# A change to a kernel

A Trainium2 kernel in raw Bass. Each change is traced through the code before it is run; then its result is given, and at the end why.

## The inputs

From the reference program:

~~~python
D_MODEL = 1024
BATCH = 1
SEQ = 256
DEPTH = 2
HEAD_DIM = 64
EPS = 1e-6
N_BRANCH = 3
CONV_WIDTH = D_MODEL
CONV_KERNEL = 31
RET_HEADS = 4
RET_QK_DIM = D_MODEL // RET_HEADS
RET_V_DIM = 2 * RET_QK_DIM
RET_CHUNK = 128
RET_THETA = 10000.0
ATTN_HEADS = D_MODEL // HEAD_DIM
ATTN_KV_HEADS = 4
ATTN_WINDOW = 128
ATTN_BLOCK = 128
ROPE_THETA = 500000.0
ROPE_DIM = HEAD_DIM // 4
IN_SPLITS = (
    2 * CONV_WIDTH,
    CONV_WIDTH,
    RET_HEADS * RET_QK_DIM,
    RET_HEADS * RET_QK_DIM,
    RET_HEADS * RET_V_DIM,
    RET_HEADS * RET_V_DIM,
    ATTN_HEADS * HEAD_DIM,
    ATTN_KV_HEADS * HEAD_DIM,
    ATTN_KV_HEADS * HEAD_DIM,
    ATTN_HEADS * HEAD_DIM,
    N_BRANCH * D_MODEL,
)
IN_WIDTH = sum(IN_SPLITS)
DEPTH_2 = 1
GRID_W = 64
CTX_LEN = 256
MIX_WIDTH = D_MODEL
RWKV_WIDTH = MIX_WIDTH // 2
HEAD_SIZE = 64
RWKV_HEADS = RWKV_WIDTH // HEAD_SIZE
FNET_WIDTH = MIX_WIDTH - RWKV_WIDTH
FNET_GROUPS = 8
FNET_GROUP_W = FNET_WIDTH // FNET_GROUPS
N_DIR = 2
def setup_inputs(seed=0):
    out = dict(first_inputs(seed))
    for name, value in second_inputs(seed + 1).items():
        if name != "x":
            out[name + "_2"] = value
    return out
def setup_inputs(seed=0):
    import zlib
    import numpy as np
    out = dict(_drawn_inputs(seed))
    spreads = {}
    factors = {'conv_b': 4.675,
     'conv_ln_g': 6.711,
     'conv_ln_b': 8.0,
     'q_norm_g': 8.0,
     'k_norm_g': 8.0,
     'attn_sink': 8.0,
     'b_ada_2': 3.519,
     'w2_decay_2': 8.0,
     'a0_2': 3.234,
     'a2_iclr_2': 4.086,
     'r_k_2': 7.064,
     'k_k_2': 4.815,
     'k_a_2': 4.4,
     'gn_g_2': 8.0,
     'gn_b_2': 31.885,
     'b_fno_2': 27.397,
     'b_router_2': 28.086,
     'b1_2': 27.611,
     'b2_2': 8.0,
     'ln2_b_2': 2.806}
    for name, (base, spread) in spreads.items():
        noise = np.random.default_rng([zlib.crc32(name.encode()), seed]).standard_normal(out[name].shape)
        drawn = base * np.exp(spread * noise) if base else spread * noise
        out[name] = __import__('jax').numpy.asarray(drawn.astype(out[name].dtype))
    for name, factor in factors.items():
        out[name] = (out[name] * factor).astype(out[name].dtype)
    return out
~~~

## The kernel

This version passes the check below. Parts that the changes do not touch are left out, as marked.

~~~python
from contextlib import ExitStack
import numpy as np
import concourse.bass as bass
from concourse import mybir
ALU = mybir.AluOpType
ACT = mybir.ActivationFunctionType
F32 = mybir.dt.float32
AX_X = mybir.AxisListType.X
P = 128
D = 1024
DC = D // P
T = 256
TC = T // P
DEPTH = 2
# ... lines 15 to 17 left out
class Signal:
    def __init__(self, ctx, nc, name, per=0, unit=1, base=0):
        self.sem = None if nc is None else ctx.enter_context(nc.semaphore(name))
        self.name, self.per, self.unit, self.base, self.n = name, per, unit, base, 0
    def at(self, turn, n):
        return self.base + n * self.unit + (0 if turn is None else turn * (self.per * self.unit))
    def now(self, turn):
        return self.at(turn, self.n)
    def one(self):
        self.n += 1
        return self.unit
def follow(before, marks, per):
    after = Signal(None, None, before.name, per, before.unit, before.base + marks * before.unit)
    after.sem = before.sem
    return after
CONST = {}
CONST_WIDTH = 0
for _name, _width in (("ones", P), ("ident", P), ("blk64", P), ("perm", P), ("dup", 2 * P), ("cosR", T), ("sinR", T),
                      ("cosA", T), ("sinA", T), ("ahead", TC * T), ("behind", TC * T), ("window", TC * T), ("pick", 2)):
    CONST[_name] = (CONST_WIDTH, CONST_WIDTH + _width)
    CONST_WIDTH += _width
SHARED_CONST = CONST["perm"][0]
def hybrid_constants():
    c = np.zeros((P, CONST_WIDTH), np.float32)
# ... lines 42 to 83 left out
PAR = {}
PAR_WIDTH = 0
for _name, _width in (("norm_g", DC), ("b_gate", 3 * DC), ("conv_b", DC), ("ln_g", DC), ("ln_b", DC),
                      ("dw", DC * TAPS), ("decay", 2 * RET_HEADS), ("qg", 1), ("kg", 1), ("sink", ATTN_HEADS)):
    PAR[_name] = PAR_WIDTH
    PAR_WIDTH += _width
def hybrid_parameters(norm_g, b_gate, conv_b, conv_ln_g, conv_ln_b, conv_dw, ret_decay, q_norm_g, k_norm_g, attn_sink):
    def down(a):
        return np.swapaxes(a.reshape(DEPTH, -1, P), 1, 2)
    def every(a):
        return np.broadcast_to(a.reshape(DEPTH, 1, -1), (DEPTH, P, a.size // DEPTH))
    taps = conv_dw.reshape(DEPTH, TAPS, DC, P).transpose(0, 3, 2, 1).reshape(DEPTH, P, DC * TAPS)
# ... lines 96 to 108 left out
PLACE = {what: n for n, what in enumerate(SEQUENCE)}
Z_PAIRS = 2 * Z_UNITS
Y_PAIRS = 16
PROJ_BANKS = 3
# ... lines 113 to 119 stand in the diff
        ("conv_y", 1), ("rot_ready", 2), ("ret_scores", 4), ("ret_weighed", 4), ("ret_o", 4), ("ret_o_out", 4),
        ("ret_mean", 1), ("ret_centred", 4), ("ret_var", 4), ("ret_y", 4),
        ("qk_squared", 5), ("qk_sum", 5), ("qk_normed", 5), ("qk_swapped", 5), ("qk_ready", 5),
        ("ada_done", 2 * ADA), ("ada_row", ADA), ("mod_part", ADA), ("cond_ready", 0),
        ("k_twice", 2), ("k_ready", 2), ("att_scores", 8), ("att_shift", 16), ("att_exp", 16), ("att_p", 16),
        ("att_turned", 16), ("att_pt", 16), ("att_o", 8), ("att_y", 8), ("mix_ready", 3), ("merged", 1),
    ):
        g[name] = Signal(ctx, nc, name, per, *more)
    g["par_in"] = Signal(ctx, nc, "par_in", 1, 16)
    g["landed"] = [Signal(ctx, nc, f"landed{i}", LAYER_UNITS // RING, 16) for i in range(RING)]
def hybrid_memory(ctx, nc, g):
    def sb(name, shape):
        g[name] = ctx.enter_context(nc.sbuf_tensor(name, [P] + shape, F32))
# ... lines 133 to 135 left out
    sb("a_buf", [DC, T])
    sb("ro", [2 * DC, T])
    sb("v_pad", [DC, T + 2 * PAD])
    sb("weighed", [2, TC, T])
# ... lines 140 to 146 stand in the diff
    sb("b_buf", [DC, T])
    sb("c_gate", [DC, T])
    sb("rq", [DC, T])
    sb("rv", [TC, 2 * D])
    sb("decays", [RET_HEADS, TC * T])
    sb("lam", [2 * RET_HEADS])
    sb("rows", [3, T])
    sb("small", [2, 8])
    sb("eps", [1])
# ... lines 156 to 164 left out
def hybrid_tensor(pe, nc, g, l):
# ... lines 166 to 174 left out
    def ada(i):
# ... lines 176 to 178 left out
        for k in range(2):
            for q in range(4):
                mm = nc.tensor.matmul(g["bank"][4][32 * q:32 * q + 32, :, :].rearrange("p a b -> p (a b)"),
                                      g["cond"][:, 2 * q + k, :], w[:, 2 * q + k, :], start=(k == 0), stop=(k == 1))
# ... lines 183 to 191 left out
    def bank_of(p):
        before = p - PROJ_BANKS
        if 0 <= before < Z_PAIRS:
            pe.wait_ge(g["z_out"].sem, g["z_out"].at(l, before + 1))
        elif before >= Z_PAIRS:
            pe.wait_ge(g["y_out"].sem, g["y_out"].at(l, before - Z_PAIRS + 1))
# ... lines 198 to 200 left out
            mm = nc.tensor.matmul(out, lhsT, rhs(c), start=(c == 0), stop=(c == n - 1))
        return mm
    def features(p, w, col, rhs=None, last=None):
        out = bank_of(p)
# ... lines 205 to 210 stand in the diff
    def z_unit(u):
        w = slot(u)
        features(2 * u, w, 0).then_inc(g["z_done"].sem, g["z_done"].one())
        features(2 * u + 1, w, 2 * P).then_inc(g["z_done"].sem, g["z_done"].one())
# ... lines 215 to 234 left out
    for c in range(DC):
        if c % 2 == 0:
            pe.wait_ge(g["x_squared"].sem, g["x_squared"].at(l, c // 2 + 1))
        mm = nc.tensor.matmul(stat[0], ones, g["b_buf"][:, c, :], start=(c == 0), stop=(c == DC - 1))
# ... lines 239 to 248 stand in the diff
            v_unit(u)
        if u in ADA_BEFORE:
            ada_turn(ADA_BEFORE[u])
    pe.wait_ge(g["conv_folded"].sem, g["conv_folded"].at(l, 1))
# ... lines 253 to 409 left out
    for i in range(4):
        if l == DEPTH - 1 and i % 2 == 0:
            norm_sum(pe, nc, g["next"], 0, i // 2)
        mm = y_pair(Z_PAIRS + 8 + i, [Z_UNITS + 6 + i // 2], (i % 2) * 2 * P, g["ao"])
    pe.wait_ge(g["merged"].sem, g["merged"].at(l, 1))
# ... lines 415 to 438 stand in the diff
    def ada_take(i):
        act.wait_ge(g["ada_done"].sem, g["ada_done"].at(l, 2 * i + 1))
        nc.scalar.activation(g["weighed"][:, 0], g["bank"][4][:, :, :], ACT.Copy).then_inc(
# ... lines 442 to 444 left out
    places += [(g["c_gate"][:, 2 * i:2 * i + 2, :], ACT.Silu) for i in range(4)]
# ... lines 446 to 448 left out
    places += [(g["r_gate"][:, 2 * i:2 * i + 2, :], ACT.Silu) for i in range(6)]
# ... lines 450 to 454 left out
    root(rows[:, 1, :], stat[1], D, "conv_root")
    act.wait_ge(g["conv_normed"].sem, g["conv_normed"].at(l, 1))
    for c in range(DC):
        ins = nc.scalar.activation(g["a_buf"][:, c, :], g["a_buf"][:, c, :], ACT.Silu,
                                   bias=par[:, PAR["ln_b"] + c:PAR["ln_b"] + c + 1],
                                   scale=par[:, PAR["ln_g"] + c:PAR["ln_g"] + c + 1])
    ins.then_inc(g["conv_silu"].sem, g["conv_silu"].one())
    for i in range(6, 8):
        take(28 + i, g["r_gate"][:, 2 * i:2 * i + 2, :], ACT.Silu)
# ... lines 464 to 468 left out
    def ret_root(h):
# ... lines 470 to 472 left out
        root(rows[:, 2, :], stat[1], RET_V, "ret_root")
    for h in range(4):
        take(36 + h, g["aq"][:, 2 * h:2 * h + 2, :], ACT.Copy)
        if h >= 2:
            ret_root(h - 2)
        ret_take(h)
    take(40, g["ak"][:, :, :], ACT.Copy)
    ret_root(2)
    take(41, g["av"][:, :, :], ACT.Copy)
    ret_root(3)
    def mix_take(p):
        act.wait_ge(g["z_done"].sem, g["z_done"].at(l, p + 1))
        i = 2 * (p - 2 * MIX)
        for j in range(2):
            b = PAR["b_gate"] + i + j
            ins = nc.scalar.activation(g["mix"][(i + j) // DC][:, (i + j) % DC, :], g["bank"][p % PROJ_BANKS][:, j, :],
                                       ACT.Identity, bias=par[:, b:b + 1])
        ins.then_inc(g["z_out"].sem, g["z_out"].one())
    for n in range(5):
# ... lines 492 to 501 left out
        root(g["prob"][:, 0], g["bank"][4][:, :, :], HEAD_DIM, "qk_root")
        if n < 4:
            take(42 + n, g["a_gate"][:, 2 * n:2 * n + 2, :], ACT.Silu)
# ... lines 505 to 512 left out
    for c in range(DC):
        for s in range(2):
            h = 2 * c + s
            act.wait_ge(g["att_shift"].sem, g["att_shift"].at(l, h + 1))
            for i in range(TC):
                nc.scalar.activation(g["prob"][:, s, i, :], g["prob"][:, s, i, :], ACT.Exp, bias=g["small"][:, s, i:i + 1],
                                     accum_out=g["small"][:, s, 4 + i:5 + i])
            nc.scalar.activation(g["small"][:, s, 2:4], g["small"][:, s, 2:4], ACT.Exp).then_inc(
# ... lines 521 to 532 left out
        if c == 5:
            act.wait_ge(g["z_out"].sem, g["z_out"].at(l, Z_PAIRS))
            for b in range(3):
                nc.scalar.activation(g["mix"][b], g["mix"][b], ACT.Sigmoid).then_inc(
# ... lines 537 to 545 stand in the diff
        both = g[name][:, :, :].rearrange("p (h s) t -> p h s t", s=2)
        x1, x2 = both[:, :, 0, :], both[:, :, 1, :]
        pool.wait_ge(g["z_out"].sem, g["z_out"].at(l, 16 + 4 * n))
        nc.gpsimd.tensor_tensor(s1, x2, sin, ALU.mult)
        nc.gpsimd.tensor_tensor(s2, x1, sin, ALU.mult).then_inc(g["pool_step"].sem, g["pool_step"].one())
        pool.wait_ge(g["pool_step"].sem, g["pool_step"].now(l))
        nc.gpsimd.tensor_tensor(x1, x1, cos, ALU.mult)
        nc.gpsimd.tensor_tensor(x2, x2, cos, ALU.mult).then_inc(g["pool_step"].sem, g["pool_step"].one())
        pool.wait_ge(g["pool_step"].sem, g["pool_step"].now(l))
        nc.gpsimd.tensor_tensor(x1, x1, s1, ALU.subtract)
        ins = nc.gpsimd.tensor_tensor(x2, x2, s2, ALU.add)
# ... lines 557 to 559 left out
def hybrid_vector(dve, nc, g, l):
    def mod_take(i):
        dve.wait_ge(g["ada_done"].sem, g["ada_done"].at(l, 2 * i + 2))
        at = l * (4 * ADA) + 4 * i
# ... lines 564 to 570 stand in the diff
    def inverse(row, root, n):
        dve.wait_ge(g[root].sem, g[root].at(l, n))
        nc.vector.reciprocal(row, row).then_inc(g["dve_step"].sem, g["dve_step"].one())
# ... lines 574 to 585 stand in the diff
        ins = nc.vector.tensor_scalar(dec[:, h, :], g["c"]("ahead"), g["lam"][:, h:h + 1], None, ALU.mult)
    ins.then_inc(g["dve_step"].sem, g["dve_step"].one())
    dve.wait_ge(g["dve_step"].sem, g["dve_step"].now(l))
    for h in range(RET_HEADS):
        ins = nc.vector.scalar_tensor_tensor(out=dec[:, h, :], in0=g["c"]("behind"), scalar=g["lam"][:, 4 + h:5 + h],
# ... lines 591 to 598 left out
        g["dve_step"].sem, g["dve_step"].one())
    dve.wait_ge(g["dve_step"].sem, g["dve_step"].now(l))
    for t in range(TAPS):
        for c in range(DC):
            w = par[:, PAR["dw"] + c * TAPS + t:PAR["dw"] + c * TAPS + t + 1]
            if t == 0:
                ins = nc.vector.tensor_scalar(y[:, c, :], v[:, c, 0:T], w, par[:, PAR["conv_b"] + c:PAR["conv_b"] + c + 1],
# ... lines 606 to 616 left out
        g["dve_step"].sem, g["dve_step"].one())
    dve.wait_ge(g["dve_step"].sem, g["dve_step"].now(l))
# ... lines 619 to 621 left out
    nc.vector.tensor_scalar(rows[:, 0, :], stat[0], 1.0 / D, None, ALU.mult).then_inc(
        g["dve_step"].sem, g["dve_step"].one())
    dve.wait_ge(g["dve_step"].sem, g["dve_step"].now(l))
    nc.vector.tensor_tensor(y[:, :, :], y[:, :, :], over(rows[:, 0, :], DC), ALU.subtract).then_inc(
        g["dve_step"].sem, g["dve_step"].one())
    dve.wait_ge(g["dve_step"].sem, g["dve_step"].now(l))
    nc.vector.tensor_tensor(fold[:, :, :], y[:, :, :], y[:, :, :], ALU.mult).then_inc(
        g["dve_step"].sem, g["dve_step"].one())
    dve.wait_ge(g["dve_step"].sem, g["dve_step"].now(l))
    nc.vector.tensor_tensor(fold[:, 0:4, :], fold[:, 0:4, :], fold[:, 4:8, :], ALU.add).then_inc(
        g["dve_step"].sem, g["dve_step"].one())
    dve.wait_ge(g["dve_step"].sem, g["dve_step"].now(l))
# ... lines 634 to 636 left out
    inverse(rows[:, 1, :], "conv_root", 1)
    nc.vector.tensor_tensor(y[:, :, :], y[:, :, :], over(rows[:, 1, :], DC), ALU.mult).then_inc(
# ... lines 639 to 649 left out
    def centre_values():
        dve.wait_ge(g["z_out"].sem, g["z_out"].at(l, 28))
        heads = g["rv"][:, :, :].rearrange("p t (h v) -> p (t h) v", v=RET_V)
        means = g["small"][:, :, :].rearrange("p a b -> p (a b)")[:, 0:TC * RET_HEADS]
        nc.vector.tensor_reduce(means, heads, AX_X, ALU.add).then_inc(g["dve_step"].sem, g["dve_step"].one())
        dve.wait_ge(g["dve_step"].sem, g["dve_step"].now(l))
        nc.vector.tensor_scalar(means, means, 1.0 / RET_V, None, ALU.mult).then_inc(g["dve_step"].sem, g["dve_step"].one())
        dve.wait_ge(g["dve_step"].sem, g["dve_step"].now(l))
# ... lines 658 to 664 left out
        nc.vector.tensor_tensor(sq, o, o, ALU.mult).then_inc(g["dve_step"].sem, g["dve_step"].one())
        dve.wait_ge(g["dve_step"].sem, g["dve_step"].now(l))
        nc.vector.tensor_tensor(sq[:, 0:2, :], sq[:, 0:2, :], sq[:, 2:4, :], ALU.add).then_inc(
            g["ret_centred"].sem, g["ret_centred"].one())
    def ret_norm(h):
        o = g["ro"][:, 4 * h:4 * h + 4, :]
        inverse(rows[:, 2, :], "ret_root", h + 1)
        nc.vector.tensor_tensor(o, o, over(rows[:, 2, :], 4), ALU.mult).then_inc(g["dve_step"].sem, g["dve_step"].one())
        dve.wait_ge(g["dve_step"].sem, g["dve_step"].now(l))
# ... lines 674 to 691 left out
    for n in range(5):
# ... lines 693 to 695 left out
        inverse(two, "qk_root", n + 1)
        gain = PAR["kg" if n == 4 else "qg"]
        nc.vector.scalar_tensor_tensor(out=src, in0=src, scalar=par[:, gain:gain + 1], in1=two,
# ... lines 699 to 702 left out
            g["dve_step"].sem, g["dve_step"].one())
        dve.wait_ge(g["dve_step"].sem, g["dve_step"].now(l))
        nc.vector.tensor_tensor(src, src, turned, ALU.add).then_inc(g["qk_ready"].sem, g["qk_ready"].one())
    def att_shift(h):
# ... lines 707 to 712 left out
        sink = par[:, PAR["sink"] + h:PAR["sink"] + h + 1]
# ... lines 714 to 716 left out
                                       op0=ALU.mult, op1=ALU.add).then_inc(g["dve_step"].sem, g["dve_step"].one())
        dve.wait_ge(g["dve_step"].sem, g["dve_step"].now(l))
        nc.vector.tensor_reduce(sm[:, s, 6:8], g["prob"][:, s], AX_X, ALU.max).then_inc(
            g["dve_step"].sem, g["dve_step"].one())
        dve.wait_ge(g["dve_step"].sem, g["dve_step"].now(l))
        nc.vector.tensor_scalar(sm[:, s, 0:2], sm[:, s, 6:8], sink, -1.0, ALU.max, ALU.mult).then_inc(
            g["dve_step"].sem, g["dve_step"].one())
        dve.wait_ge(g["dve_step"].sem, g["dve_step"].now(l))
        nc.vector.tensor_scalar(sm[:, s, 2:4], sm[:, s, 0:2], sink, None, ALU.add).then_inc(
            g["att_shift"].sem, g["att_shift"].one())
    def att_norm(h):
        dve.wait_ge(g["att_exp"].sem, g["att_exp"].at(l, h + 1))
        s = h % 2
        nc.vector.tensor_tensor(sm[:, s, 4:6], sm[:, s, 4:6], sm[:, s, 2:4], ALU.add).then_inc(
            g["dve_step"].sem, g["dve_step"].one())
        dve.wait_ge(g["dve_step"].sem, g["dve_step"].now(l))
        nc.vector.reciprocal(sm[:, s, 4:6], sm[:, s, 4:6]).then_inc(g["dve_step"].sem, g["dve_step"].one())
        dve.wait_ge(g["dve_step"].sem, g["dve_step"].now(l))
        for i in range(TC):
            ins = nc.vector.tensor_scalar(g["prob"][:, s, i, :], g["prob"][:, s, i, :], sm[:, s, 4 + i:5 + i], None, ALU.mult)
# ... lines 737 to 743 left out
    def y_take(i, b):
        dve.wait_ge(g["y_done"].sem, g["y_done"].at(l, 4 * b + i + 1))
        bank = g["bank"][(Z_PAIRS + 4 * b + i) % PROJ_BANKS][:, :, :]
        if b == 0:
            nc.vector.tensor_tensor(merged[:, 2 * i:2 * i + 2, :], bank, g["mix"][0][:, 2 * i:2 * i + 2, :], ALU.mult).then_inc(
                g["y_out"].sem, g["y_out"].one())
            return
        nc.vector.tensor_tensor(spare[:, 2 * i:2 * i + 2, :], bank, g["mix"][b][:, 2 * i:2 * i + 2, :], ALU.mult).then_inc(
            g["y_out"].sem, g["y_out"].one())
        dve.wait_ge(g["y_out"].sem, g["y_out"].at(l, 4 * b + i + 1))
        ins = nc.vector.tensor_tensor(merged[:, 2 * i:2 * i + 2, :], merged[:, 2 * i:2 * i + 2, :],
                                      spare[:, 2 * i:2 * i + 2, :], ALU.add)
# ... lines 756 to 758 left out
            ins.then_inc(g["dve_step"].sem, g["dve_step"].one())
            dve.wait_ge(g["dve_step"].sem, g["dve_step"].now(l))
# ... lines 761 to 777 left out
    last = l == DEPTH - 1
# ... lines 779 to 791 left out
    for i in range(4):
        dve.wait_ge(g["y_done"].sem, g["y_done"].at(l, 12 + i + 1))
        nc.vector.tensor_tensor(xT[:, 2 * i:2 * i + 2, :], xT[:, 2 * i:2 * i + 2, :],
                                g["bank"][(Z_PAIRS + 12 + i) % PROJ_BANKS][:, :, :], ALU.add).then_inc(
            g["y_out"].sem, g["y_out"].one())
    dve.wait_ge(g["y_out"].sem, g["y_out"].at(l, Y_PAIRS))
def hybrid_loads(sp, nc, g, l):
    for n, (kind, u) in enumerate(SEQUENCE):
        if n < RING:
            sp.wait_ge(g["y_done"].sem, 1 + l * (Y_PAIRS - 2 * (RING - 1 - n)))
        else:
            was, v = SEQUENCE[n - RING]
            if was == "ada":
                sp.wait_ge(g["ada_done"].sem, g["ada_done"].at(l, 2 * v + 1))
            elif v < Z_UNITS:
                sp.wait_ge(g["z_done"].sem, g["z_done"].at(l, 2 * (v + 1)))
            else:
                sp.wait_ge(g["y_done"].sem, g["y_done"].at(l, OUT_Y[v - Z_UNITS]))
        if kind == "ada":
            src = g["w_ada"][:, :, bass.ds(l * (ADA * UNIT) + u * UNIT, UNIT)]
        elif u < Z_UNITS:
            src = g["w_in"][bass.ds(l, 1), :, u * UNIT:(u + 1) * UNIT]
        else:
            name, i = next((x, u - Z_UNITS - a) for x, a, b in OUT_UNITS if a <= u - Z_UNITS < b)
            row, col = (D * (i % 2), UNIT * (i // 2)) if name == "w_ret_out" else (0, UNIT * i)
# ... lines 817 to 822 stand in the diff
NC = 4
DIRS = 2
DN = DIRS * NC
SHIFTED = 16
# ... lines 827 to 867 left out
MIX_PAR = {}
MIX_PAR_WIDTH = 0
for _name, _width in (("ln0_g", DC), ("ln0_b", DC), ("b_ada", 6 * DC), ("mu", SHIFTED), ("w0", DN), ("a0", DN),
                      ("r_k", DN), ("k_k", NC), ("k_a", NC), ("gn_g", NC), ("gn_b", NC), ("b_fno", NC),
                      ("ln1_g", DC), ("ln1_b", DC), ("ln2_g", DC), ("ln2_b", DC), ("cond", 2 * DC)):
    MIX_PAR[_name] = MIX_PAR_WIDTH
    MIX_PAR_WIDTH += _width
def mixer_parameters(ln0_g, ln0_b, b_ada, mu_shift, w0, a0, r_k, k_k, k_a, gn_g, gn_b, b_fno, ln1_g, ln1_b, ln2_g, ln2_b,
                     c, c_ctx):
    rows = [a.reshape(-1, P).T for a in (ln0_g, ln0_b, b_ada, mu_shift, w0, a0, r_k, k_k, k_a, gn_g, gn_b, b_fno,
                                         ln1_g, ln1_b, ln2_g, ln2_b)]
    cond = np.stack([c.reshape(-1, P).T, c_ctx.reshape(-1, P).T], axis=2).reshape(P, 2 * DC)
    return np.concatenate(rows + [cond], axis=1)
def mixer_signals(ctx, nc, g):
# ... lines 882 to 892 left out
    ):
        g[name] = Signal(ctx, nc, name, per, *more)
    g["mix_in"] = Signal(ctx, nc, "mix_dma", 6, 16)
    g["ctx_in"] = Signal(ctx, nc, "ctx_in", 1, 16)
    g["x_part"] = Signal(ctx, nc, "x_part", DC)
def mixer_memory(ctx, nc, g):
    def sb(name, shape):
        g[name] = ctx.enter_context(nc.sbuf_tensor(name, [P] + shape, F32))
        return g[name]
# ... lines 902 to 931 left out
    at = 0
# ... lines 933 to 944 left out
def mixer_loads(sp, nc, g):
    for n, u in enumerate(IN_ORDER):
        if n >= RING:
            sp.wait_ge(g["p_done"].sem, g["p_done"].at(None, IN_DONE[n - RING]))
        else:
            sp.wait_ge(g["y_done"].sem, g["y_done"].at(DEPTH - 1, OUT_Y[len(OUT_Y) - RING + n]))
        src = g["w_in2"][0, :, u * UNIT:(u + 1) * UNIT]
        sp.dma_start(g["ring"][:, n % RING], src.rearrange("(k p) n -> p k n", p=P)).then_inc(
            g["landed_b"][n % RING].sem, g["landed_b"][n % RING].one())
    sp.wait_ge(g["y_kept"].sem, g["y_kept"].at(STEPS - 1, 1))
    for i in range(MO_UNITS):
        u = IN_UNITS + i
        sp.dma_start(g["ring"][:, u % RING], g["w_out2"][0, :, i * UNIT:(i + 1) * UNIT].rearrange("(k p) n -> p k n", p=P)).then_inc(
# ... lines 958 to 964 left out
        before = [x.n for x in counts]
# ... lines 966 to 972 left out
def mixer_pool(pool, nc, g, moe):
    pool.wait_ge(g["y_done"].sem, g["y_done"].at(DEPTH - 1, 5))
    pool.dma_start(g["stack"][:, :, 0:T], g["ctxT"]).then_inc(g["ctx_in"].sem, g["ctx_in"].one())
    pool.wait_ge(g["y_done"].sem, g["y_done"].at(DEPTH - 1, 9))
# ... lines 977 to 989 left out
    pool.wait_ge(g["y_out"].sem, g["y_out"].at(None, DEPTH * Y_PAIRS))
    nc.gpsimd.memset(g["lat_pad"][:, :, :, :], 0.0)
    nc.gpsimd.memset(g["ctx_pad"][:, :, :], 0.0).then_inc(g["wf_zero"].sem, g["wf_zero"].one())
    moe_early_loads(pool, nc, moe)
# ... lines 994 to 1034 left out
def norm_scale(dve, nc, g, half):
    mod, mp, side = g["mod"], g["mpar"], 1 - half
    gain, bias = (mp[:, MIX_PAR[name]:MIX_PAR[name] + DC] for name in ("ln0_g", "ln0_b"))
    a, b = g["affine"][:, 2 * half, :], g["affine"][:, 2 * half + 1, :]
    if half == 0:
        dve.wait_ge(g["mod_part"].sem, g["mod_part"].at(DEPTH - 1, ADA))
# ... lines 1041 to 1059 left out
def norm_root(act, nc, g, half):
# ... lines 1061 to 1063 left out
    nc.scalar.activation(g["lnrow"][:, 0, :], g["bank"][5][:, 0, :], ACT.Sqrt, bias=g["eps2"][:, 0:1], scale=1.0 / D).then_inc(
# ... lines 1065 to 1070 left out
        ins = nc.scalar.activation(g["stack"][:, c, cols], src[:, c, cols], ACT.Identity,
                                   scale=g["affine"][:, 2 * half, c:c + 1], bias=g["affine"][:, 2 * half + 1, c:c + 1])
    ins.then_inc(g["h_done"].sem, g["h_done"].one())
def mixer_tensor(pe, nc, g):
# ... lines 1075 to 1080 left out
    def project(n, u, ctx):
        w = slot(n)
        for j in range(4):
# ... lines 1084 to 1088 left out
            elif q == 1:
                pe.wait_ge(g["y_out"].sem, g["y_out"].at(None, DEPTH * Y_PAIRS))
# ... lines 1091 to 1143 left out
    def chunk(bank, c, at=0):
# ... lines 1145 to 1155 left out
    def step(turn):
# ... lines 1157 to 1324 left out
    for turn in each_turn(g, 2 * STEPS, SCAN):
        step(turn)
# ... lines 1327 to 1365 left out
def mixer_scalar(act, nc, g):
    flat = [b[:, :, :].rearrange("p a b -> p (a b)") for b in g["bank"]]
    mp = g["mpar"]
    def par(name, i=0):
        return mp[:, MIX_PAR[name] + i:MIX_PAR[name] + i + 1]
# ... lines 1371 to 1401 left out
    def key_exp(half):
        norms = g["norms"][half]
        act.wait_ge(g["kk_root"].sem, g["kk_root"].at(None, 2 * half + 1))
        nc.scalar.activation(norms, norms, ACT.Exp, scale=-0.5).then_inc(g["kk_root"].sem, g["kk_root"].one())
    def take_lora(half, group, first, part):
# ... lines 1407 to 1409 left out
        for d in range(DIRS):
            ins = nc.scalar.activation(dst[:, d * NC + c, half * T:(half + 1) * T], g["bank"][first + d][:, c % 2, :],
                                       ACT.Sigmoid, bias=par(name, d * NC + c))
# ... lines 1413 to 1433 left out
    for d in range(DIRS):
        nc.scalar.activation(g["excl"][d][:, :, 0:T], g["excl"][d][:, :, 0:T], ACT.Exp, scale=LOG_W)
    nc.scalar.activation(g["total"][:, :, 0:STEPS], g["total"][:, :, 0:STEPS], ACT.Exp, scale=LOG_W).then_inc(
        g["exps_ready"].sem, g["exps_ready"].one())
    for d in range(DIRS):
        ins = nc.scalar.activation(g["incl"][d][:, :, 0:T], g["incl"][d][:, :, 0:T], ACT.Exp, scale=-LOG_W)
# ... lines 1440 to 1445 left out
    def aside(i, k, d):
# ... lines 1447 to 1454 left out
        if 25 <= n < 37:
# ... lines 1456 to 1460 left out
            if kind == 0:
                nc.scalar.activation(excl, excl, ACT.Exp, scale=LOG_W)
            if kind == 1:
                ins = nc.scalar.activation(g["grow"][:, dd * NC + c:dd * NC + c + 2, :], incl, ACT.Exp, scale=LOG_W)
                if part == 7:
                    ins.then_inc(g["exps_ready"].sem, g["exps_ready"].one())
            if kind == 2:
                if part == 8:
                    late = g["total"][:, :, STEPS:2 * STEPS]
                    nc.scalar.activation(late, late, ACT.Exp, scale=LOG_W)
                    act.wait_ge(g["exps_ready"].sem, g["exps_ready"].at(None, 3))
                ins = nc.scalar.activation(incl, incl, ACT.Exp, scale=-LOG_W)
                if part == 11:
                    ins.then_inc(g["exps_ready"].sem, g["exps_ready"].one())
    def step(turn):
# ... lines 1476 to 1508 left out
        if lat:
            for d in range(DIRS):
                act.wait_ge(g["y_step"].sem, g["y_step"].at(i, d + 2))
                t0 = i * C2 if d == 0 else (STEPS - 1) * C2 - i * C2
                ins = nc.scalar.activation(g["yy"][:, d * NC:(d + 1) * NC, bass.ds(t0, C2)],
# ... lines 1514 to 1530 left out
    for n in GN_ORDER:
        nc.scalar.activation(g["squares"][:, n, :], g["squares"][:, n, :], ACT.Exp, scale=-0.5).then_inc(
# ... lines 1533 to 1541 left out
    nc.scalar.activation(g["res_row"], g["bank"][1][:, 0, :], ACT.Sqrt, bias=g["eps3"][:, 0:1], scale=1.0 / D).then_inc(
# ... lines 1543 to 1555 left out
def mixer_vector(dve, nc, g):
# ... lines 1557 to 1560 left out
    def par(name, i=0):
# ... lines 1562 to 1661 left out
        ins = key_gain(0, c)
# ... lines 1663 to 1674 left out
        ins = decay_scan(0, dc)
# ... lines 1676 to 1678 left out
        ins = decay_turn(0, dc)
    settle(ins)
    for dc in range(0, DN, 2):
        ins = decay_pair(0, dc)
# ... lines 1683 to 1685 left out
        ins = key_mix(0, dc)
# ... lines 1687 to 1689 left out
        ins = rate_apply(0, dc)
# ... lines 1691 to 1750 left out
    def stage(turn, part, early=True):
        lat_, i = turn >= STEPS, turn % STEPS
        for d in range(DIRS):
            h = slice(d * NC, (d + 1) * NC)
            s = bass.ds(chunk_start(lat_, i, d), C2)
            if part == 0:
# ... lines 1757 to 1759 left out
                if lat_:
                    own = bass.ds(chunk_start(False, i, d), C2)
# ... lines 1762 to 1788 left out
    def new_state(turn):
        lat_, i = turn >= STEPS, turn % STEPS
        dve.wait_ge(g["summed"].sem, g["summed"].at(turn, 1))
        for d in range(DIRS):
            h = slice(d * NC, (d + 1) * NC)
            m = (STEPS if lat_ else 0) + (i if d == 0 else STEPS - 1 - i)
            tot = g["total"][:, h, bass.ds(m, 1)].to_broadcast([P, NC, C2])
            ins = v.tensor_tensor(g["ST"][(turn + 1) % 2][:, h, :], g["sum"][:, h, :], tot, ALU.mult)
        ins.then_inc(g["state_ready"].sem, g["state_ready"].one())
    def step(turn):
# ... lines 1799 to 1815 left out
        for k in range(LEVELS):
# ... lines 1817 to 1832 left out
            if lat_ and k < LEVELS - 1:
                for d in range(DIRS):
# ... lines 1835 to 1840 left out
                    elif i == 2 and n < 4:
                        ins = v.tensor_scalar(g["cat"][:, NC + n, :], bank, par("b_fno", n), None, ALU.add)
# ... lines 1843 to 1848 left out
                if i == 0:
                    for dc in (2 * k, 2 * k + 1):
                        ins = v.scalar_tensor_tensor(out=g["bonus_in"][:, dc, :], in0=g["m_r"][:, dc % NC, :],
                                                     scalar=par("r_k", dc), in1=kd[:, dc, T:2 * T], op0=ALU.mult, op1=ALU.mult)
# ... lines 1853 to 1866 left out
    for turn in each_turn(g, 2 * STEPS, SCAN):
        step(turn)
    yy = g["yy"]
    dve.wait_ge(g["fill_out"].sem, g["fill_out"].at(STEPS - 1, 8))
    for m in range(2):
        for n in GN_ORDER[2 * m:2 * m + 2]:
            dve.wait_ge(g["gn_root"].sem, g["gn_root"].at(None, 2 * m + (n > 1) + 1))
            for dc in (2 * n, 2 * n + 1):
                ins = v.scalar_tensor_tensor(out=yy[:, dc, :], in0=flat[n][:, (dc % 2) * T:(dc % 2 + 1) * T],
                                             scalar=par("gn_g", dc % NC), in1=squares[:, n, (dc % 2) * T:(dc % 2 + 1) * T],
# ... lines 1877 to 1881 left out
        for n in GN_ORDER[2 * m:2 * m + 2]:
            for dc in (2 * n, 2 * n + 1):
                ins = v.scalar_tensor_tensor(out=yy[:, dc, :], in0=yy[:, dc, :], scalar=par("gn_b", dc % NC),
# ... lines 1885 to 1904 left out
    for c in range(DC):
        v.scalar_tensor_tensor(out=xT[:, c, :], in0=xT[:, c, :], scalar=par("ln1_g", c), in1=g["res_row"], op0=ALU.mult,
# ... lines 1907 to 1930 left out
def moe_signals(ctx, nc, g, hyb):
# ... lines 1932 to 1934 left out
    ):
        g[name] = Signal(ctx, nc, name, per, 1, base)
    for name, spent, base, per in (
        ("u_first", "x_sum", 0, 1), ("ga_done", "conv_sum", 1, 1), ("gb_done", "ret_scores", 1, 1), ("st_done", "ret_o", 1, 1),
        ("ht_done", "ret_var", 0, 1), ("ga_out", "x_root", 1, 1), ("st_out", "conv_root", 1, 1), ("ht_out", "decay_ready", 0, 1),
        ("bsel_ready", "x_squared", 1, 1), ("selg_ready", "h_ready", 0, 1), ("hid_ready", "decay_sum", 0, 1),
# ... lines 1941 to 1943 left out
        ("gates_out", "att_exp", 0, 1), ("top_set", "att_p", 0, 1), ("h_made", "ret_root", 0, 4),
        ("turned_out", "qk_root", 0, 2), ("turns_set", "lambda_ready", 0, 1), ("zeros_set", "pool_step", 0, 1),
# ... lines 1946 to 1948 left out
    ):
        g[name] = follow(hyb[spent], DEPTH * hyb[spent].per + base, per)
    g["extra_in"] = [follow(g["start_in"], g["start_in"].per, 1), Signal(ctx, nc, "extra_in", 1, 16)]
def moe_memory(ctx, nc, g):
    def sb(name, shape, dt=F32, parts=P):
        g[name] = ctx.enter_context(nc.sbuf_tensor(name, [parts] + shape, dt))
        return g[name]
# ... lines 1956 to 1972 left out
    sb("before", [EXTRA, N_EXPERTS])
    sb("onehot", [EXTRA, N_EXPERTS])
    sb("work", [EXTRA, N_EXPERTS])
    sb("which", [EXTRA])
# ... lines 1977 to 2001 left out
def moe_loads(sp, nc, g):
    def unit(e, j, slot):
        if j < 4:
            rows = g["w1"][0, bass.ds(e, 1), (j // 2) * 4 * P:(j // 2 + 1) * 4 * P, :]
            src = rows.rearrange("o (p c) n -> p (o c) n", c=4)[:, 2 * (j % 2):2 * (j % 2) + 2, :]
            return sp.dma_start(slot.rearrange("p (c n) -> p c n", c=2), src)
        rows = g["w2"][0, bass.ds(e, 1), (j - 4) * 4 * P:(j - 3) * 4 * P, :]
        return sp.dma_start(slot.rearrange("p (c n) -> p c n", c=4), rows.rearrange("o (p c) n -> p (o c) n", c=4))
    def landed(j):
        return g["e_landed"][j]
    for j in (1, 2, 0):
        if j == 2:
            sp.wait_ge(g["mo_done"].sem, g["mo_done"].at(None, 4))
        unit(0, j, g["slots"][j]).then_inc(landed(j).sem, landed(j).unit)
    for dst, what in (("grids", g["grids_dram"]), ("b2", g["b2_dram"][0]), ("b1", g["b1_dram"][0])):
        sp.dma_start(g[dst][:, :], what).then_inc(g["late_in"].sem, g["late_in"].one())
# ... lines 2018 to 2021 left out
    turns = moe_turns(sp, g)
    sp.wait_ge(g["jobs_set"].sem, g["jobs_set"].at(None, 1))
    def job(t, units):
        e = KEPT if type(t) is int else sp.value_load(g["jobs"][0:1, bass.ds(t, 1)], min_val=0, max_val=N_EXPERTS - 1)
        for j in units:
            sp.wait_ge(g["e_unit"].sem, t * E_UNITS + (j + 1))
            unit(e, j, g["slots"][j]).then_inc(landed(j).sem, landed(j).unit)
    with sp.Fori(1, KEPT) as t:
        job(t, range(E_UNITS))
    job(KEPT, range(4))
    with sp.Fori(KEPT + 1, turns) as t:
# ... lines 2033 to 2188 left out
def moe_scalar(act, nc, g):
# ... lines 2190 to 2192 left out
        ins = nc.scalar.activation(g["h3"][:, c, :], g["xT"][:, c, :], ACT.Identity, scale=g["mod"][:, SC2 + c, 0:1],
                                   bias=g["folded"][:, 0, c:c + 1])
# ... lines 2195 to 2198 left out
    nc.scalar.activation(g["finrow"][0:1, 0, 0:1], g["eps3"][0:1, 0:1], ACT.Exp)
# ... lines 2200 to 2205 left out
    for t in range(TC):
        ins = nc.scalar.activation(g["odds"][:, t, :], g["logit"][:, t, :], ACT.Exp, bias=g["few"][:, t, 0:1])
# ... lines 2208 to 2242 left out
    nc.scalar.activation(g["finrow"][0:1, 1, 0:1], g["eps3"][0:1, 0:1], ACT.Sqrt)
# ... lines 2244 to 2248 left out
    nc.scalar.activation(g["finrow"][:, 0, :], g["bank"][5][:, 0, :], ACT.Sqrt, bias=g["eps3"][:, 0:1], scale=1.0 / D).then_inc(
        g["fin_root"].sem, g["fin_root"].one())
    for c in range(DC):
        act.wait_ge(g["fin_scaled"].sem, g["fin_scaled"].at(None, c + 1))
        b = MIX_PAR["ln2_b"] + c
        nc.scalar.activation(g["xT"][:, c, :], g["xT"][:, c, :], ACT.Identity, bias=g["mpar"][:, b:b + 1]).then_inc(
            g["x_done"].sem, g["x_done"].one())
def moe_vector(dve, nc, g):
    v = nc.vector
    flat = [b[:, :, :].rearrange("p a b -> p (a b)") for b in g["bank"]]
    mp, mod, xT = g["mpar"], g["mod"], g["xT"]
# ... lines 2260 to 2266 left out
        ins = v.max(top[:, t, :], logit[:, t, :])
# ... lines 2268 to 2272 left out
        ins = v.tensor_scalar(g["equal"][:, t, :], logit[:, t, :], top[:, t, TOP_K - 1:TOP_K], None, ALU.is_equal)
# ... lines 2274 to 2277 left out
        ins = v.tensor_tensor_scan(g["count"][:, t, :], g["c"]("ones")[:, 0:N_EXPERTS], g["equal"][:, t, :], 0.0,
                                   ALU.mult, ALU.add)
# ... lines 2280 to 2282 left out
        ins = v.tensor_scalar(g["count"][:, t, :], g["count"][:, t, :], few[:, t, 1:2], float(TOP_K), ALU.add, ALU.is_le)
# ... lines 2284 to 2300 left out
        ins = v.tensor_scalar(g["gate_map"][:, t, 0:N_EXPERTS], g["odds"][:, t, :], few[:, t, 3:4], None, ALU.mult)
# ... lines 2302 to 2311 left out
    def choose(e):
        for t in range(TC):
            ins = v.tensor_scalar(g["sel"][:, t, :], g["ec"]("slot"), g["rank"][:, t, bass.ds(e, 1)], None, ALU.is_equal)
        return ins
    def choose_gated(e):
        for t in range(TC):
            ins = v.tensor_scalar(g["selg"][:, t], row(g["ec"]("slot"), 2), g["rank"][:, t, bass.ds(e, 1)],
                                  g["gate_map"][:, t, bass.ds(e, 1)], ALU.is_equal, ALU.mult)
        return ins
    def choose_bias(e):
        return v.tensor_scalar(g["bsel"][:, :], g["c"]("ones")[:, 0:SLOTS], g["bhot"][:, bass.ds(e, 1)], None, ALU.mult)
# ... lines 2323 to 2340 left out
    before, onehot, work, which, shift_by = g["before"], g["onehot"], g["work"], g["which"], g["shift_by"]
# ... lines 2342 to 2410 left out
    for c in range(DC):
        a = MIX_PAR["ln2_g"] + c
# ... lines 2413 to 2417 left out
def program(nc, w, out):
    with ExitStack() as ctx:
        shared = dict(w)
        shared["hybrid"] = shared["mixer"] = True
        shared["bank"] = [ctx.enter_context(nc.psum_tensor(f"bank{i}", [P, 2, T], F32)) for i in range(8)]
        for name, shape in (("ring", [RING, DC, UNIT]), ("xT", [DC, T]), ("shared_cons", [SHARED_CONST]), ("mod", [6 * DC, 2]),
# ... lines 2424 to 2430 stand in the diff
        with ExitStack() as scope:
            hybrid_memory(scope, nc, hyb)
        hyb["c"] = lambda name: shared["c"](name) if CONST[name][1] <= SHARED_CONST else \
            hyb["cons"][:, CONST[name][0] - SHARED_CONST:CONST[name][1] - SHARED_CONST]
        hybrid_signals(ctx, nc, hyb)
        for name, shape in (("moec", [MOE_CONST_WIDTH]), ("wr", [DC, N_EXPERTS]), ("folded", [2, DC])):
            shared[name] = ctx.enter_context(nc.sbuf_tensor(name, [P] + shape, F32))
        mix = dict(shared)
        mix["y_done"], mix["y_out"], mix["mod_part"] = hyb["y_done"], hyb["y_out"], hyb["mod_part"]
# ... lines 2440 to 2443 left out
        mix["x_scaled"] = follow(hyb["conv_y"], DEPTH * hyb["conv_y"].per, 1)
        mix["x_centred"] = follow(hyb["merged"], DEPTH * hyb["merged"].per, 4)
        mix["wf_zero"] = Signal(ctx, nc, "wf_zero", 2)
        mix["landed_b"] = [follow(s, DEPTH * s.per, mixer_units(i)) for i, s in enumerate(hyb["landed"])]
        mix["norm_step"] = follow(hyb["conv_silu"], DEPTH * hyb["conv_silu"].per, 10)
# ... lines 2449 to 2455 stand in the diff
        moe["e_landed"] = [follow(s, s.per, 1) for s in mix["landed_b"]] \
            + [Signal(ctx, nc, f"landed{i}", 1, 16) for i in range(RING, E_UNITS)]
        moe["moe_in"] = Signal(ctx, nc, "moe_in", 3, 16)
        moe["late_in"] = Signal(ctx, nc, "late_in", 3, 16)
        moe["e_dve"] = follow(mix["init_dve"], INIT_DVE, None)
        moe["all_out"] = Signal(ctx, nc, "all_out", None)
        layer_names = [name for name, x in hyb.items() if isinstance(x, Signal) and name not in shared]
        hyb["next"] = mix
        block = ctx.enter_context(nc.Block())
        @block.sync
        def _(sp):
# ... lines 2467 to 2473 stand in the diff
            mixer_loads(sp, nc, mix)
            moe_loads(sp, nc, moe)
            for i in range(4):
                sp.wait_ge(moe["x_done"].sem, moe["x_done"].at(None, 2 * i + 2))
                sp.dma_start(out[:, 2 * i:2 * i + 2, :], shared["xT"][:, 2 * i:2 * i + 2, :]).then_inc(out_done.sem, out_done.one())
# ... lines 2479 to 2484 stand in the diff
            moe_pool(pool, nc, moe)
# ... lines 2486 to 2495 stand in the diff
            moe_scalar(act, nc, moe)
        @block.vector
        def _(dve):
            nc.vector.memset(hyb["cond"][:, :, :], 0.0)
# ... lines 2500 to 2506 stand in the diff
            moe_vector(dve, nc, moe)
# ... lines 2508 to 2514 stand in the diff
            moe_tensor(pe, nc, moe)
        every = [s for g in (hyb, mix, moe) for s in g.values() if isinstance(s, Signal)]
        wrong = [(s.name, s.n, s.per) for s in every if s.per is not None and s.n != s.per]
        assert not wrong, wrong
def kernel(**inputs):
# ... lines 2520 to 2530 left out
    arrays["cons_dram"] = hybrid_constants()
    arrays["par_dram"] = np.ascontiguousarray(hybrid_parameters(*(i[k] for k in (
# ... lines 2533 to 2546 left out
~~~

## The check

Each version is built for the chip and then run in the instruction-level simulator with its race detector on. The run must end, and the outputs must be finite and agree with the reference within bounds. A version can fail by a data race, a semaphore race, a deadlock, NaN or inf, wrong values, a read of memory that it has not written, or a refusal by the build. The simulator fills memory that was never written with NaN and refuses most reads of bytes that still belong to an earlier tile.

## Change 1, to the kernel above

~~~diff
--- before.py
+++ after.py
@@ -113,7 +113,7 @@
 A_Q, A_KV, R_QK, R_VV, R_GATE, C_GATE, A_GATE, MIX = 18, 20, 6, 10, 14, 4, 21, 23
 def hybrid_signals(ctx, nc, g):
     for name, per, *more in (
-        ("x_squared", 4), ("x_sum", 1), ("x_root", 1), ("conv_root", 1), ("ret_root", 4), ("qk_root", 5), ("h_ready", 1), ("dve_step", 120), ("pool_step", 4),
+        ("x_squared", 4), ("x_sum", 1), ("x_root", 1), ("conv_root", 1), ("ret_root", 4), ("qk_root", 5), ("h_ready", DC), ("dve_step", 120), ("pool_step", 4),
         ("z_done", Z_PAIRS), ("z_out", Z_PAIRS), ("y_done", Y_PAIRS, 1, 1), ("y_out", Y_PAIRS, 1, 4),
         ("decay_sum", 1), ("decay_ready", 1), ("lambda_ready", 1),
         ("conv_tap", 8 * TAPS), ("conv_folded", 1), ("conv_sum", 2), ("conv_centred", 1), ("conv_normed", 1), ("conv_silu", 1),
@@ -140,7 +140,7 @@
     sb("ak", [2, T])
     sb("av", [TC, 2 * P])
     sb("pair", [2, T])
-    sb("par", [PAR_WIDTH])
+    sb("par", [DEPTH, PAR_WIDTH])
     sb("cons", [CONST_WIDTH - SHARED_CONST])
     sb("cond", [DC, 32])
     sb("hT", [DC, T])
@@ -205,6 +205,8 @@
         rhs = g["hT"] if rhs is None else rhs
         for j in range(2):
             for k in range(DC):
+                if p == 0 and j == 0:
+                    pe.wait_ge(g["h_ready"].sem, g["h_ready"].at(l, k + 1))
                 mm = nc.tensor.matmul(out[:, j, :], w[:, k, col + j * P:col + (j + 1) * P], rhs[:, k, :],
                                       start=(k == 0), stop=(k == DC - 1))
         return mm
@@ -239,10 +241,11 @@
     mm.then_inc(g["x_sum"].sem, g["x_sum"].one())
     pe.wait_ge(g["cond_ready"].sem, 1)
     ada(0)
-    pe.wait_ge(g["h_ready"].sem, g["h_ready"].at(l, 1))
     for u in range(R_GATE):
         if u and u in ADA_BEFORE:
             ada(ADA_BEFORE[u])
+        if l == 0 and u == 1:
+            pe.wait_ge(g["cons_in"].sem, g["cons_in"].at(None, 1))
         if u < R_VV:
             z_unit(u)
         else:
@@ -415,24 +418,32 @@
     for i in range(4):
         mm = y_pair(Z_PAIRS + 12 + i, [Z_UNITS + 8 + i // 2], (i % 2) * 2 * P, g["merged_buf"])
 def hybrid_scalar(act, nc, g, l):
-    par = g["par"]
+    par = g["par"][:, l]
     def take(p, out, func):
         act.wait_ge(g["z_done"].sem, g["z_done"].at(l, p + 1))
         nc.scalar.activation(out, g["bank"][p % PROJ_BANKS][:, :, :], func).then_inc(g["z_out"].sem, g["z_out"].one())
+    def root_table():
+        nc.scalar.activation(g["rows"][0:1, 0, 0:1], g["eps"][0:1, 0:1], ACT.Sqrt)
+    if l:
+        root_table()
     for i in range(4):
         act.wait_ge(g["y_out"].sem, g["y_out"].at(l, i - 3))
         nc.scalar.activation(g["b_buf"][:, 2 * i:2 * i + 2, :], g["xT"][:, 2 * i:2 * i + 2, :], ACT.Square).then_inc(
             g["x_squared"].sem, g["x_squared"].one())
-    act.wait_ge(g["par_in"].sem, g["par_in"].at(l, 1))
-    a = PAR["decay"]
-    nc.scalar.activation(g["lam"][:, :], par[:, a:a + 8], ACT.Exp).then_inc(
-        g["lambda_ready"].sem, g["lambda_ready"].one())
+    if l == 0:
+        nc.scalar.activation(g["cond"][:, :, 0:2], g["mpar"][:, MIX_PAR["cond"]:MIX_PAR["cond"] + 2 * DC].rearrange(
+            "p (c s) -> p c s", s=2), ACT.Silu).then_inc(g["cond_ready"].sem, 1)
+        root_table()
     def root(out, ssq, n, signal):
         nc.scalar.activation(out, ssq, ACT.Sqrt, bias=g["eps"][:, 0:1], scale=1.0 / n).then_inc(
             g[signal].sem, g[signal].one())
     stat, rows = [g["bank"][7][:, 0, :], g["bank"][3][:, 0, :]], g["rows"]
     act.wait_ge(g["x_sum"].sem, g["x_sum"].at(l, 1))
     root(rows[:, 0, :], stat[0], D, "x_root")
+    act.wait_ge(g["par_in"].sem, g["par_in"].at(None, 1))
+    a = PAR["decay"]
+    nc.scalar.activation(g["lam"][:, :], par[:, a:a + 8], ACT.Exp).then_inc(
+        g["lambda_ready"].sem, g["lambda_ready"].one())
     act.wait_ge(g["decay_sum"].sem, g["decay_sum"].at(l, 1))
     nc.scalar.activation(g["decays"][:, :, :], g["decays"][:, :, :], ACT.Exp, scale=-1.0).then_inc(
         g["decay_ready"].sem, g["decay_ready"].one())
@@ -537,9 +548,8 @@
                     g["mix_ready"].sem, g["mix_ready"].one())
 def hybrid_pool(pool, nc, g, l):
     step = g["pool_step"]
-    pool.wait_ge(g["y_out"].sem, g["y_out"].at(l, 0))
-    pool.dma_start(g["par"][:, :], g["par_dram"][bass.ds(l, 1), :, :].rearrange("o p n -> (o p) n")).then_inc(
-        g["par_in"].sem, g["par_in"].one())
+    if l == 0:
+        pool.wait_ge(g["cons_in"].sem, g["cons_in"].at(None, 1))
     cos, sin = (g["c"](n).unsqueeze(1).to_broadcast([P, RET_HEADS, T]) for n in ("cosR", "sinR"))
     s1, s2 = (g["ro"][:, 4 * i:4 * i + 4, :] for i in range(2))
     for n, name in enumerate(("rq", "rk")):
@@ -564,7 +574,7 @@
         bias = g["mpar"][:, bass.ds(at + MIX_PAR["b_ada"], 4)].unsqueeze(2).to_broadcast([P, 4, 2])
         nc.vector.tensor_tensor(g["mod"][:, bass.ds(at, 4), :], g["bank"][5][:, 0, 0:8].rearrange("p (n s) -> p n s", s=2),
                                 bias, ALU.add).then_inc(g["mod_part"].sem, g["mod_part"].one())
-    par, step, rows, sm = g["par"], g["dve_step"], g["rows"], g["small"]
+    par, step, rows, sm = g["par"][:, l], g["dve_step"], g["rows"], g["small"]
     stat = [g["bank"][7][:, 0, :], g["bank"][3][:, 0, :]]
     def over(row, n):
         return row.unsqueeze(1).to_broadcast([P, n, T])
@@ -574,12 +584,14 @@
         dve.wait_ge(g["dve_step"].sem, g["dve_step"].now(l))
     xT, hT = g["xT"], g["hT"]
     inverse(rows[:, 0, :], "x_root", 1)
-    dve.wait_ge(g["par_in"].sem, g["par_in"].at(l, 1))
+    dve.wait_ge(g["par_in"].sem, g["par_in"].at(None, 1))
     for c in range(DC):
         ins = nc.vector.scalar_tensor_tensor(out=hT[:, c, :], in0=xT[:, c, :],
                                              scalar=par[:, PAR["norm_g"] + c:PAR["norm_g"] + c + 1],
                                              in1=rows[:, 0, :], op0=ALU.mult, op1=ALU.mult)
-    ins.then_inc(g["h_ready"].sem, g["h_ready"].one())
+        ins.then_inc(g["h_ready"].sem, g["h_ready"].one())
+    if l == 0:
+        dve.wait_ge(g["cons_in"].sem, g["cons_in"].at(None, 1))
     dve.wait_ge(g["lambda_ready"].sem, g["lambda_ready"].at(l, 1))
     dec = g["decays"]
     for h in range(RET_HEADS):
@@ -817,6 +829,9 @@
             src = g[name][bass.ds(l, 1), row:row + D, col:col + UNIT]
         sp.dma_start(g["ring"][:, n % RING], src.rearrange("o (k p) n -> p (o k) n", p=P)).then_inc(
             g["landed"][n % RING].sem, g["landed"][n % RING].one())
+        if l == 0 and n == 1:
+            sp.dma_start(g["cons"][:, :], g["cons_dram"][:, SHARED_CONST:CONST_WIDTH]).then_inc(
+                g["cons_in"].sem, g["cons_in"].one())
 OUT_Y = (2, 4, 5, 6, 7, 8, 10, 12, 14, 16)
 OUT_UNITS = (("w_conv_out", 0, 2), ("w_ret_out", 2, 6), ("w_attn_out", 6, 8), ("w_out", 8, 10))
 C2 = 64
@@ -2424,7 +2439,9 @@
                             ("mpar", [MIX_PAR_WIDTH]), ("eps3", [1])):
             shared[name] = ctx.enter_context(nc.sbuf_tensor(name, [P] + shape, F32))
         shared["c"] = lambda name: shared["shared_cons"][:, CONST[name][0]:CONST[name][1]]
-        start_in = Signal(ctx, nc, "start_in", 4, 16)
+        start_in = Signal(ctx, nc, "start_in", 3, 16)
+        shared["cons_in"] = Signal(ctx, nc, "cons_in", 1, 16)
+        shared["start_in"] = start_in
         eps_set = Signal(ctx, nc, "eps_set", 1)
         out_done = Signal(ctx, nc, "out_done", 4, 16)
         hyb = dict(shared)
@@ -2449,7 +2466,6 @@
         mix["init_dve"] = follow(hyb["dve_step"], DEPTH * hyb["dve_step"].per, INIT_DVE)
         moe = dict(shared)
         moe["mo_done"], moe["x_part"] = mix["mo_done"], mix["x_part"]
-        moe["start_in"] = start_in
         with ExitStack() as scope:
             moe_memory(scope, nc, moe)
         moe_signals(ctx, nc, moe, hyb)
@@ -2467,7 +2483,6 @@
             sp.dma_start(shared["xT"][:, :, :], shared["x"]).then_inc(start_in.sem, start_in.one())
             sp.dma_start(shared["shared_cons"][:, :], shared["cons_dram"][:, 0:SHARED_CONST]).then_inc(
                 start_in.sem, start_in.one())
-            sp.dma_start(hyb["cons"][:, :], shared["cons_dram"][:, SHARED_CONST:CONST_WIDTH]).then_inc(start_in.sem, start_in.one())
             sp.dma_start(shared["mpar"][:, :], shared["mpar_dram"]).then_inc(start_in.sem, start_in.one())
             for l in each_turn(hyb, DEPTH, layer_names):
                 hybrid_loads(sp, nc, hyb, l)
@@ -2479,6 +2494,8 @@
             sp.wait_ge(out_done.sem, out_done.at(None, 4))
         @block.gpsimd
         def _(pool):
+            pool.dma_start(hyb["par"][:, :, :], shared["par_dram"].rearrange("l p n -> p l n")).then_inc(
+                hyb["par_in"].sem, hyb["par_in"].one())
             for l in each_turn(hyb, DEPTH, layer_names):
                 hybrid_pool(pool, nc, hyb, l)
             mixer_pool(pool, nc, mix, moe)
@@ -2486,10 +2503,7 @@
         @block.scalar
         def _(act):
             act.wait_ge(eps_set.sem, 1)
-            act.wait_ge(start_in.sem, start_in.at(None, 4))
-            nc.scalar.activation(hyb["cond"][:, :, 0:2],
-                                 shared["mpar"][:, MIX_PAR["cond"]:MIX_PAR["cond"] + 2 * DC].rearrange(
-                                     "p (c s) -> p c s", s=2), ACT.Silu).then_inc(hyb["cond_ready"].sem, 1)
+            act.wait_ge(start_in.sem, start_in.at(None, 3))
             for l in each_turn(hyb, DEPTH, layer_names):
                 hybrid_scalar(act, nc, hyb, l)
             mixer_scalar(act, nc, mix)
@@ -2500,7 +2514,7 @@
             nc.vector.memset(shared["eps3"][:, :], LN_EPS)
             nc.vector.memset(hyb["eps"][:, :], EPS).then_inc(eps_set.sem, eps_set.one())
             dve.sem_inc(hyb["y_out"].sem, hyb["y_out"].base)
-            dve.wait_ge(start_in.sem, start_in.at(None, 4))
+            dve.wait_ge(start_in.sem, start_in.at(None, 3))
             for l in each_turn(hyb, DEPTH, layer_names):
                 hybrid_vector(dve, nc, hyb, l)
             mixer_vector(dve, nc, mix)
@@ -2508,7 +2522,7 @@
         @block.tensor
         def _(pe):
             pe.sem_inc(hyb["y_done"].sem, hyb["y_done"].base)
-            pe.wait_ge(start_in.sem, start_in.at(None, 4))
+            pe.wait_ge(start_in.sem, start_in.at(None, 3))
             for l in each_turn(hyb, DEPTH, layer_names):
                 hybrid_tensor(pe, nc, hyb, l)
             mixer_tensor(pe, nc, mix)
~~~

### Trace

1. The hunks, in order.
- `h_ready` goes from 1 to `DC` = 8 per layer.
- `par` becomes [2, PAR_WIDTH].
- `features` waits for `h_ready` per chunk at `p == 0, j == 0`. The single PE wait before the unit loop goes, and PE waits for `cons_in` at `u == 1` of layer 0.
- ACT takes `par[:, l]`, gains `root_table` (a write of `rows[0:1, 0, 0:1]`), makes `cond` inside layer 0, and moves the `par_in` wait and the `lam` Exp after `x_root`.
- Pool loses its `y_out` wait and the per-layer `par` DMA, and waits for `cons_in` in layer 0.
- DVE takes `par[:, l]`, increments `h_ready` on every chunk, and waits for `cons_in`.
- SP issues the `cons` DMA after unit n = 1.
- `start_in` drops to 3, `cons_in` is new, and `start_in` moves into `shared`.
- One `par` DMA runs before the Pool layer loop. The waits on `start_in` become 3.

2. `h_ready` counts. DVE runs `ins.then_inc(...one())` for c = 0..7, so the semaphore climbs 1..8 in layer 0 and 9..16 in layer 1. PE waits `at(l, k + 1)`: l=0 k=0 is 1, k=4 is 5, k=7 is 8; l=1 k=0 is 9, k=7 is 16. Chunk k of `hT` is written by the instruction that carries increment k+1. The j=1 group and every later p follow k=7 in PE program order. `n` reaches 8 = per. The reused `selg_ready` is `follow(hyb[spent], DEPTH * hyb[spent].per + base, per)`, so its base becomes 16, the real total.

3. Is `l` a Python number, as `if l == 0` and `[:, l]` need? The base code branches on `l == DEPTH - 1` around instruction emission, which needs one. `each_turn` is left out in part, with `before = [x.n for x in counts]` printed. Five engines pass through the same signals and the end check wants `n == per`, so counts made by an earlier engine must survive another engine's loop.

4. `par_in` is counted once, before Pool's loop, giving n = 1 = per and a semaphore of 16. ACT and DVE wait `at(None, 1)` = 16. Does a later signal follow `par_in` from `DEPTH * per` = 32, now never reached? The printed follow lists do not name it; parts of them are left out.

5. The `par` DMA. `rearrange("l p n -> p l n")` gives [128, 2, W], matching the destination. Partitions lie in dim 0 on the SBUF side, as the Trainium skill's SBUF page requires. W = 8+24+8+8+8+248+8+1+1+16 = 330, so growth is 1320 bytes per partition; the total cannot be formed. Layer slices read `par[:, l]`, and both layers land before the wait. The old overwrite between layers is gone.

6. Removed Pool wait `y_out.at(l, 0)`. Can layer 1 Pool work touch `ro` while layer 0 uses it? Its first compute is behind `z_out.at(1, 16)`. Those are ACT increments from layer 1, after ACT waited `y_out.at(1, i - 3)` for i = 3, that is `at(1, 0)`, all of layer 0's. Layer 0's uses of `ro` precede its final `y_out`. The `z_out` wait carries the order.

7. `start_in` now gets three DMAs: `xT`, `shared_cons`, `mpar`. Total 48, waited as `at(None, 3)` = 48. Only the full sum is waited for, so partial completions do not mislead. `extra_in[0]` uses `g["start_in"].per` = 3, so its base is 48. `moe = dict(shared)` still finds the name. `layer_names` excludes names in `shared`, so neither `start_in` nor `cons_in` is handled per layer.

8. `cons` readers. SP issues it in layer 0 after the loads n = 0 and n = 1, whose waits are `y_done` ≥ 1, met by PE's `sem_inc`. `one()` runs once, n = 1. DVE waits before `ahead`; Pool waits before `cosR`. PE waits only at u = 1. Shared constants end before `perm`, so `pick` lies in `cons` too. At the end of u = 0, `ada_turn(ADA_BEFORE[u])` can run: `ada(0)` stands before the loop, and `if u and u in ADA_BEFORE` implies that 0 is a key. Its body is left out, yet turning four 32-row strips into `bank[5][:, 0, 0:8]` is probably what `pick` is for. Does PE then read `cons` before its own wait?

9. Follow that read. The row comes from `ada_take`, defined in ACT after `act.wait_ge(g["decay_sum"].sem, ...)`. DVE raises `decay_sum` after computing decays from `ahead` and `behind`, behind its own `cons_in` wait. So the chain is DMA, `cons_in`, DVE, `decay_sum`, ACT `ada_take`, `ada_row`, PE turn. The turn must wait for the row's copy, through the `ada_row` signal; that wait line is left out, but the turn consumes `weighed`. The early read is therefore ordered transitively, and PE's later reads of `perm` and the like come after u = 1.

10. Does moving things make a cycle? ACT: squares, `cond`, `root_table`, `x_sum`, `x_root`, `par_in`, `lam`, `decay_sum`. PE: `x_squared`, `x_sum`, then `cond_ready`, `ada(0)`, `h_ready`. DVE: `x_root`, `par_in`, `hT`, `cons_in`, `lambda_ready`, decays. Each wait points to something earlier on another engine, and `x_sum` needs neither `cond` nor `lam`. Nothing circles back.

11. `cond` write. ACT waited `eps_set` (raised by the last memset, after the `cond` memset on the FIFO DVE) and `start_in` 48 for `mpar`. PE reads after `cond_ready` ≥ 1. The literal increment leaves `n` at 0 = per.

12. `root_table`. It reads `eps` after `eps_set`, partition 0, fp32, SBUF: legal. In layer 1 the last DVE users of `rows[:, 0, :]` in layer 0 are the conv mean and its subtraction, before `conv_normed`, which ACT waited for. Within a layer the later `root(rows[:, 0, :], ...)` rewrites that cell on the same engine with no semaphore tied to the dummy. It is write after write, not a read after write. The skill calls the ScalarE queue strict FIFO, but states no write ordering for the detector. DVE reads the row after `x_root`, from the second write. This is a residual doubt.

13. `lam` moved later: in layer 1 ACT has waited all of layer 0's `y_out`, so DVE's old `lam` reads are over. DVE still waits `lambda_ready.at(l, 1)`.

14. Layout: buffers after `par` shift by about 1320 bytes, while mixer buffers reuse the closed scope. The mixer's early DMA into `stack` goes out at `y_done` 5 of the last layer. Which bytes it overlays is left out; buffers ahead of `par` have not moved.

15. Weighing. No printed line gives a certain fault. The riskiest new access is PE's reading of `cons` at the end of u = 0, closed through `act.wait_ge(g["decay_sum"].sem, ...)` before `ada_take`. Remaining doubts are the shifted overlay, the dummy write and hidden uses of `par_in`. The forecast is a pass.

Verdict before the run: it passes the check (chance of passing: 80 in 100).

### Result

The version failed with a data race.

~~~text
RaceCondition: Single-core race (core 0)
WRITE(rows) without proper synchronization with prior op WRITE(rows) which is Activation instruction #6, but this WRITE is only synchronized with Activation instructions through #4.
Prior Instruction I-606 : ACT Activation out=[dt.float32@rows_set:[[768, 1], [1, 1]]] in=[dt.float32@eps_set:[[1, 1], [1, 1]], 0, 1, 0] func=ActivationFunctionType.Sqrt 
Current Instruction I-608 : ACT Activation wait:S[x_sum]>=1 out=[dt.float32@rows_set:[[768, 128], [1, 256]]] in=[dt.float32@bank7_set:[[512, 128], [1, 256]], dt.float32@eps_set:[[1, 128], [1, 1]], 0.0009765625, 0] func=ActivationFunctionType.Sqrt  update:S[x_root]++1
~~~

## Trying a fix

The message names two ACT writes of `rows`: I-606, the `Sqrt` of `root_table`, is Activation instruction #6; I-608, the `x_root` write, is synchronized only through #4. In layer 0 ACT issues four squares (#1 to #4), the `cond` Silu (#5), then the dummy (#6). The wait `x_sum` >= 1 goes back through PE to `x_squared`, hence only to #4. Both writes cover `rows[0:1, 0, 0:1]`. Step 12 left this as a doubt; the added line in `root_table` sets it off. In layer 1 the dummy precedes the squares, so it is covered. A repair can use a cell whose next writer follows a signal raised after the dummy. Row 1 is next written for `conv_root`, behind DVE work that waited for `x_root`. Its place keeps the table preload where the change put it.

~~~diff
--- before.py
+++ after.py
@@ -424,5 +424,5 @@
         nc.scalar.activation(out, g["bank"][p % PROJ_BANKS][:, :, :], func).then_inc(g["z_out"].sem, g["z_out"].one())
     def root_table():
-        nc.scalar.activation(g["rows"][0:1, 0, 0:1], g["eps"][0:1, 0:1], ACT.Sqrt)
+        nc.scalar.activation(g["rows"][0:1, 1, 0:1], g["eps"][0:1, 0:1], ACT.Sqrt)
     if l:
         root_table()
~~~

The dummy no longer overlaps row 0. Before row 1 is rewritten, ACT has waited for `decay_sum`, which DVE raises after `x_root`, a later ACT completion than the dummy. In layer 1 the old DVE uses of row 1 lie before `conv_normed`, for which ACT waited. Counts and space are unchanged. Remaining risk: a left-out early use of row 1, and a second fault behind the first, such as the shifted overlay. A pass is likely. Chance of passing: 83 in 100.

The patched version passed the check.

The check confirms that the patched version runs without the race; it was not run on a chip. Moving the dummy to row 1 cures the overlap: `decay_sum` now stands between it and the row's next write. It adds no wait and keeps the preload. The try's view that `conv_root` makes row 1's next write is a guess in part, since nearby ACT and DVE lines are left out. An increment on the dummy with an ACT wait would also serve.

## Why change 1 failed

The deciding rule comes from the message: an ACT write that overlaps an earlier ACT write needs that one's completion proved by a wait or an explicit drain, and ACT's queue order does not count. Before the change ACT had no dummy write in `rows`, so nothing of its own stood unproven in row 0 when `x_root` was written.

Harm on a chip is unclear (not run). The Trainium skill calls ScalarE's queue strict FIFO on its PSUM page, and its VectorE page reports stale same-engine reads after writes; this case is a write after a write. If the dummy landed last, one element of the root row would be wrong.

The trace in hindsight. Step 12 reached the exact pair, then set it aside as "write after write, not a read after write" and "a residual doubt", without settling whether the detector accepts queue order. Asking what the `x_sum` wait proves would have sharpened it: the `x_squared` increments stand before both the Silu and `root_table()` in layer 0. The neighbouring DVE code also puts a `dve_step` increment and wait between dependent instructions of one engine.

Step 15's "No printed line gives a certain fault" is therefore false, and it ranked the `cons` read above the real pair. Its forecast of a pass was wrong. Step 12 also did not separate the layers: in layer 1 `root_table()` precedes the Squares, so the `x_sum` wait covers it there. The 330 columns, the 1320 bytes and the semaphore value of 48 hold. The patched version passes with the early `cons` read of steps 8 and 9 left as it was.

To carry over. When a dummy activation is added to preload a table, find the next read or write of its output cell, on its own engine as on any other, and check that a wait or an explicit drain ahead of that access proves the dummy complete. An increment issued before the dummy does not prove it; one on the dummy, or on a later compute instruction of its engine, does.
